# A change to a kernel

A Trainium2 kernel in raw Bass. Each change is traced through the code before it is run; then its result is given, and at the end why.

## The inputs

From the reference program:

~~~python
D_MODEL = 2048
BATCH = 1
SEQ = 512
DEPTH = 1
CHUNK = 64
D_RNN = D_MODEL
LRU_HEADS = 8
LRU_BLOCK = D_RNN // LRU_HEADS
LRU_C = 8.0
CONV_W = 4
D_POOL = D_MODEL // 2
POOL_WINDOWS = (2, 4, 8, 16)
POOL_GROUPS = len(POOL_WINDOWS)
POOL_GW = D_POOL // POOL_GROUPS
N_BRANCH = 2
D_IN = 2 * D_RNN + D_POOL + N_BRANCH * D_MODEL
D_FF = 5632
FFN_CONV_W = 3
N_ADA = 6
EPS = 1e-6
kernel_name = "hybrid_rglru_pool_streaming_trunk"
_drawn_inputs = setup_inputs
def setup_inputs(seed: int = 0) -> dict:
    key = jax.random.key(seed)
    ks = jax.random.split(key, 32)
    L, D = DEPTH, D_MODEL
    f32 = jnp.float32
    def nrm(k, shape, fan_in, mult=1.0):
        return jax.random.normal(k, shape, f32) * (mult * fan_in ** -0.5)
    def small(k, shape, s=0.02):
        return jax.random.normal(k, shape, f32) * s
    u = jax.random.uniform(ks[10], (L, D_RNN), f32, 0.9, 0.999)
    sig = u ** (1.0 / LRU_C)
    lam = jnp.log(sig) - jnp.log1p(-sig)
    return {
        "x": jax.random.normal(ks[0], (BATCH, SEQ, D), f32),
        "c": jax.random.normal(ks[1], (BATCH, D), f32),
        "ada_w": nrm(ks[2], (L, D, N_ADA * D), D, 0.5),
        "ada_b": small(ks[3], (L, N_ADA * D)),
        "norm_mix_g": 1.0 + small(ks[4], (L, D)),
        "w_in": nrm(ks[5], (L, D, D_IN), D),
        "b_in": small(ks[6], (L, D_IN)),
        "conv_w": nrm(ks[7], (L, CONV_W, D_RNN), CONV_W),
        "conv_b": small(ks[8], (L, D_RNN)),
        "lru_wa": nrm(ks[9], (L, LRU_HEADS, LRU_BLOCK, LRU_BLOCK), LRU_BLOCK),
        "lru_ba": small(ks[11], (L, D_RNN)),
        "lru_wx": nrm(ks[12], (L, LRU_HEADS, LRU_BLOCK, LRU_BLOCK), LRU_BLOCK),
        "lru_bx": small(ks[13], (L, D_RNN)),
        "lru_lambda": lam,
        "pool_w": nrm(ks[14], (L, POOL_GROUPS, POOL_GW, POOL_GW), POOL_GW),
        "pool_b": small(ks[15], (L, D_POOL)),
        "pool_scale": 1.0 + small(ks[16], (L, D_POOL), 0.1),
        "proj_a": nrm(ks[17], (L, D_RNN, D), D_RNN),
        "proj_b": nrm(ks[18], (L, D_POOL, D), D_POOL),
        "w_out": nrm(ks[19], (L, D, D), D),
        "norm_ffn_g": 1.0 + small(ks[20], (L, D)),
        "w_up": nrm(ks[21], (L, D, 2 * D_FF), D),
        "ffn_conv_w": nrm(ks[22], (L, FFN_CONV_W, 2 * D_FF), FFN_CONV_W),
        "ffn_conv_b": small(ks[23], (L, 2 * D_FF)),
        "w_down": nrm(ks[24], (L, D_FF, D), D_FF),
        "final_g": 1.0 + small(ks[25], (D,)),
    }
def setup_inputs(seed=0):
    import zlib
    import numpy as np
    out = dict(_drawn_inputs(seed))
    spreads = {}
    factors = {'norm_mix_g': 8.0,
     'b_in': 4.934,
     'conv_b': 4.944,
     'lru_wa': 2.674,
     'lru_ba': 45.294,
     'lru_bx': 21.689,
     'pool_b': 22.136,
     'pool_scale': 3.803,
     'norm_ffn_g': 8.0,
     'ffn_conv_b': 8.0,
     'final_g': 2.718}
    for name, (base, spread) in spreads.items():
        noise = np.random.default_rng([zlib.crc32(name.encode()), seed]).standard_normal(out[name].shape)
        drawn = base * np.exp(spread * noise) if base else spread * noise
        out[name] = jnp.asarray(drawn.astype(out[name].dtype))
    for name, factor in factors.items():
        out[name] = (out[name] * factor).astype(out[name].dtype)
    return out
~~~

## The kernel

This version passes the check below. Parts that the changes do not touch are left out, as marked.

~~~python
import concourse.bass as bass
from concourse import mybir
from contextlib import ExitStack
F32 = mybir.dt.float32
F32R = mybir.dt.float32r
ALU = mybir.AluOpType
ACT = mybir.ActivationFunctionType
P = 128
KB = 1024
QT = 4
UC = 256
EPS = 1e-6
LRU_C = 8.0
WINDOWS = (2, 4, 8, 16)
PAD = 16
RAW, SPLIT = 4, 2
STAGE0 = 7
CHUNK = 2
STAGE = 4
MC = 512
class Steps:
    def __init__(self, sem):
        self.sem, self.n, self.i, self.per = sem, 0, None, 0
    def done(self, instruction):
        self.n += 1
        instruction.then_inc(self.sem, 1)
    def wait(self, engine):
        engine.wait_ge(self.sem, self.n if self.i is None else self.i * self.per + self.n)
    def loop(self, i, per):
        self.i, self.per, self.first = i, per, self.n
    def end(self, turns):
        assert self.n - self.first == self.per, (self.n - self.first, self.per)
        self.n = self.first + self.per * turns
        self.i = None
def trunk_kernel(nc, x, c, ada_w, ada_b, norm_mix_g, w_in, b_in, conv_w, conv_b, lru_wa, lru_ba, lru_wx,
                 lru_bx, lru_lambda, pool_w, pool_b, pool_scale, proj_a, proj_b, w_out, norm_ffn_g, w_up,
                 ffn_conv_w, ffn_conv_b, w_down, final_g, out):
    S, D = x.shape[1], x.shape[2]
    NT = D // P
    ST = S // P
    NQ = NT // QT
    DF = w_down.shape[1]
    GROUPS = DF // P // QT
    HEADS = lru_wa.shape[1]
    TAPS = conv_w.shape[1]
    PAIRS = NT // 2
    PT = pool_b.shape[1] // P
    GT, XP, GA, GB = NT, 2 * NT, 2 * NT + PT, 3 * NT + PT
# ... lines 49 to 51 left out
    U_PW = U_GB0 + NQ
    U_GB1 = U_PW + 2
    U_B = U_GB1 + NQ
    B_SEG = 6
    B_TURNS = 3
    EARLY = 2
    R_BLOCK = EARLY + 2 * B_TURNS
    U_B2 = U_B + 2 * B_SEG * B_TURNS
    U_R = U_B2 + 4
    R_SEG = 9
    R_HEADS = 4
    R_TURNS = HEADS // R_HEADS
    U_M = U_R + R_SEG * HEADS
    U_O = U_M + 8 * PAIRS
    U_F = U_O + 4 * PAIRS
    U_L = U_F + 16
    F_SEG = 24
    U_D = U_L + F_SEG * (GROUPS - 1)
    UNITS = U_D + 8
    TWO = R_TURNS
    def rows(w):
        return w.rearrange("(t p) n -> p t n", p=P)
# ... lines 74 to 80 left out
    resid_spill = nc.dram_tensor("resid_spill", (P, NT, S), F32, kind="Internal").ap()
    pool_spill = nc.dram_tensor("pool_spill", (P, NT, S), F32, kind="Internal").ap()
    def by_tile(v):
        return v.rearrange("a (t p) -> (a t) p", p=P)
    FT = 2 * DF // P
# ... lines 86 to 91 left out
    NP = len(packs)
# ... lines 93 to 103 left out
    with ctx:
        def sem(name):
            return ctx.enter_context(nc.semaphore(name))
        base = -(-nc.sbuf_base // 64) * 64
        top = [0]
        def at(name, shape, dt, offset):
            size = 4
            for n in shape[1:]:
                size *= n
            top[0] = max(top[0], offset + size)
            return nc.alloc_sbuf_tensor_at(name, shape, dt, offset=base + offset)
        TILE = 4 * S
        PAIR = 2 * TILE
# ... lines 117 to 148 left out
        xr = at("xr", [P, 2, S], F32, Z1)
        xr_hi = at("xr_hi", [P, 2, S], F32R, Z1 + PAIR)
        xr_lo = at("xr_lo", [P, 2, S], F32R, Z1 + 2 * PAIR)
# ... lines 152 to 155 left out
        merged = at("merged", [P, NT, S], F32, C)
# ... lines 157 to 160 left out
        W = Z1 + 7 * PAIR
        UNIT = 4 * QT * UC
# ... lines 163 to 165 left out
        K = W + (RAW + 2 * SPLIT) * UNIT
# ... lines 167 to 181 left out
        gate_a = at("gate_a", [P, 2, S], F32, K4 + 4 * MC)
        pb_in = at("pb_in", [P, 2, S], F32, K4 + 4 * MC + PAIR)
        assert base + top[0] <= nc.sbuf_usable_end, (base + top[0], nc.sbuf_usable_end)
        ps = ctx.enter_context(nc.psum_tensor("ps", [P, 8, S], F32))
        def col(name, t, n=1):
            if isinstance(t, int):
                return par[:, place[name] + t:place[name] + t + n]
            return par[:, bass.ds(t + place[name], n)]
        def cols(tensor, t, n=1):
            return tensor[:, t:t + n] if isinstance(t, int) else tensor[:, bass.ds(t, n)]
# ... lines 192 to 207 left out
        gate_ready, pb_made = sem("gate_ready"), sem("pb_made")
# ... lines 209 to 211 left out
        xr_ready, xr_hi_ready, xr_lo_ready = sem("xr_ready"), sem("xr_hi_ready"), sem("xr_lo_ready")
# ... lines 213 to 215 left out
        pb_back, merged_ready, mg_hi, mg_lo = sem("pb_back"), sem("merged_ready"), sem("mg_hi"), sem("mg_lo")
# ... lines 217 to 227 left out
        LATER = GT1 // QT
        CH = NT // CHUNK
        QC = 2 * CH
        SHARE = {b: () if b < 2 else ((0, 1), (6,))[b % 2] for b in range(2 * NQ)}
        def chunk_of(n):
            return n // CH, n % CH, n % CH in SHARE[n // CH]
        def summed(n):
            ours = sum(chunk_of(m)[2] for m in range(n + 1))
            return CHUNK * (n + 1 - ours), ours
        X_BEFORE = {1: 0, 2: 1, 3: 2, 4: 3}
        UNIT_BEFORE = {11: 0, 12: 1, 18: 2, 20: 3}
        SPLIT_FIRST = 13
        SPLIT_AFTER = (9, 13, 17)
        split_due = {QC * (q + 1) + k: 3 * q + 2 + r for q in range(NQ - 1) for r, k in enumerate(SPLIT_AFTER)}
        h_lo_due = {QC * (q + 1) + 1: q for q in range(NQ - 1)}
        B_FEED = (0, 1, 2, 3)
        R_FEED = (0, 1, 2, 4)
        R_SUM = (1, 2, 4, 5)
        EARLY_FEED = ((U_P3, U_P3 + 1, U_P3 + 3, U_GB0), (U_GB0 + 2, U_PW + 1, U_GB1, U_GB1 + 1))
        EARLY_SUM = ((U_P3 + 1, U_P3 + 2, U_GB0, U_GB0 + 1), (U_GB0 + 3, U_GB1, U_GB1 + 1, U_GB1 + 2))
        LRU_UNITS = [U_R + R_SEG * k + 6 for k in range(R_HEADS)]
        assert sorted(u % RAW for u in LRU_UNITS) == list(range(RAW))
        def lru_extra(u):
            return sum(k % RAW == u % RAW and k <= u for k in LRU_UNITS), 1
        def win_of(p):
            return (win_a, win_b)[p % 2]
        def span(start, n):
            return slice(start, start + n) if isinstance(start, int) else bass.ds(start, n)
        block = ctx.enter_context(nc.Block())
        @block.sync
        def _(sp):
            def load(u, src, i=None, n=0, dst=None):
                if i is not None:
                    sp.wait_ge(lo_made, i * n + (u - RAW + 1))
                elif u >= RAW:
                    sp.wait_ge(lo_made, u - RAW + 1)
                sp.dma_start(w_raw[:, u % RAW] if dst is None else dst, src).then_inc(w_loaded[u % RAW], 16)
            def at_reg(v):
                return v if isinstance(v, int) else sp.snap(v)
            def win(tile, q):
                return win_v[:, q * QT:(q + 1) * QT, span(at_reg(tile * P), UC)]
            def ada0(n):
                blk, k = first_blocks[n // CH], n % CH
                if n >= STAGE0:
                    rows_done, shares_done = summed(n - STAGE0)
                    if chunk_of(n - STAGE0)[2]:
                        sp.wait_ge(shared0, shares_done)
                    else:
                        sp.wait_ge(mac0, rows_done)
                sp.dma_start(ada_stage0[:, n % STAGE0], ada_v[:, k * CHUNK:(k + 1) * CHUNK, blk * MC:(blk + 1) * MC]
                             ).then_inc(ada0_in[n % STAGE0], 16)
            def p_unit(u):
                return win(XP + 2 * (u % 3), u // 3) if u < U_P3 else win(XP + 6, u - U_P3)
# ... lines 281 to 313 left out
            def proj_b_unit(j, k):
                return pb_v[:, k * QT:(k + 1) * QT, span(at_reg(j * UC), UC)]
# ... lines 316 to 338 left out
            def out_unit(k, d):
                return wout_v[:, k * QT:(k + 1) * QT, span(at_reg(d * UC), UC)]
# ... lines 341 to 352 left out
            def up(q, g, p):
                return wup_v[:, q * QT:(q + 1) * QT, span(at_reg(g * (QT * P) + ((p // 2) * UC + (p % 2) * DF)), UC)]
            def down(d, g):
                return wdn_v[:, span(at_reg(g * QT), QT), d * UC:(d + 1) * UC]
# ... lines 357 to 390 left out
        def _(pe):
            def products(u, outs, hi, lo, ks=range(QT), start=True, stop=True, slot_of=None, last=True, i=None, n=0,
                         wait=True, tile_ready=None, tile0=0):
                if wait:
                    pe.wait_ge(lo_made, u + 1 if i is None else i * n + (u + 1))
                s = u % SPLIT
                order = [(m, a) for m in range(len(outs)) for a in range(len(ks))]
                if tile_ready is not None:
                    order.sort(key=lambda ma: ma[1])
                for m, a in order:
                        o, k = outs[m], ks[a]
                        if tile_ready is not None and m == 0:
                            pe.wait_ge(tile_ready, tile0 + k + 1)
                        block_of = k if slot_of is None else slot_of[a]
                        wh = w_hi[:, s, block_of, m * P:(m + 1) * P]
                        wl = w_lo[:, s, block_of, m * P:(m + 1) * P]
                        pe.matmul(o, wh, hi(k), start=start and a == 0, stop=False)
                        pe.matmul(o, wh, lo(k), start=False, stop=False)
                        mm = pe.matmul(o, wl, hi(k), start=False, stop=stop and a == len(ks) - 1)
                if last:
                    mm.then_inc(unit_done, 1)
            def banks(b):
                return [ps[:, b], ps[:, b + 1]]
            def tiles(hi, lo, q):
                return (lambda k: hi[:, q * QT + k]), (lambda k: lo[:, q * QT + k])
            def over_model(u, b, hi, lo, i=None, n=0, nq=NQ, qs=None):
                for q in range(nq) if qs is None else qs:
                    products(u + q, banks(b), *tiles(hi, lo, q), start=q == 0, stop=q == nq - 1, i=i, n=n)
            def turn_packs(ns):
                for n in ns:
                    r = pack_rows[n]
                    mm = pe.transpose(ps[:, 4 + n // 4, (n % 4) * P:(n % 4) * P + r], pack_in[0:r, n], ident[0:r, 0:r])
                mm.then_inc(par_turned, 1)
# ... lines 424 to 434 left out
            def spread(bank):
                for s in range(ST):
                    mm = pe.matmul(ps[:, bank, s * P:(s + 1) * P], rstd_wide[:, s], ident[:], start=True, stop=True)
                mm.then_inc(rstd_spread, 1)
            def position_sums(pairs, bank, sem_):
                pe.wait_ge(sq_used, pairs)
                for s in range(ST):
                    mm = pe.matmul(ps[:, bank, s:s + 1], sq_sum[:, s * P:(s + 1) * P], ones[:, 0:1], start=True, stop=True)
                mm.then_inc(sem_, 1)
# ... lines 444 to 456 left out
            def reduce0(b):
                pe.wait_ge(mac0, summed(CH * (b + 1) - 1)[0])
                for m in range(QT):
                    mm = pe.matmul(ps[:, 6 + b % 2, b * QT + m:b * QT + m + 1], ada_acc0[:, b % 2, m * P:(m + 1) * P],
                                   ones[:, 0:1], start=not SHARE[b] and m == 0, stop=m == QT - 1)
                mm.then_inc(reduced0, 1)
            def reduce(seg, bank, i=None, segs=0):
                pe.wait_ge(mac, NT * (seg + 1) if i is None else i * (segs * NT) + NT * (seg + 1))
                for m in range(QT):
                    mm = pe.matmul(ps[:, bank, m:m + 1], ada_acc[:, m * P:(m + 1) * P], ones[:, 0:1], start=True, stop=True)
                mm.then_inc(reduced, 1)
# ... lines 468 to 492 left out
            for g, b in enumerate((2, 4, 6, 0)):
                if g == 3:
                    pe.wait_ge(gate_ready, 1)
                products(U_PW + g // 2, banks(b), (lambda k, g=g: pool_hi[:, 2 * g + k]),
                         (lambda k, g=g: pool_lo[:, 2 * g + k]), ks=range(2), slot_of=[2 * (g % 2), 2 * (g % 2) + 1],
                         last=g % 2 == 1, wait=g % 2 == 0)
            pe.wait_ge(yb_f, 1)
            over_model(U_GB1, 2, col_hi, col_lo)
# ... lines 501 to 510 left out
            with pe.Fori(0, R_TURNS) as i:
                n = R_SEG * R_HEADS
                for head in range(R_HEADS):
                    u, seg = U_R + head * R_SEG, R_BLOCK + head
                    over_model(u, 0, col_hi, col_lo, i, n, qs=(0,))
                    reduce(seg - 1, 4, i, R_HEADS)
                    over_model(u, 0, col_hi, col_lo, i, n, qs=(1, 2, 3))
                    over_model(u + 4, 2, col_hi, col_lo, i, n, qs=(0, 1))
                    pe.wait_ge(xr_lo_ready, i * R_HEADS + (head + 1))
                    for gate in range(2):
                        products(u + 6, banks(4 + 2 * gate), lambda k: xr_hi[:, k], lambda k: xr_lo[:, k], ks=range(2),
                                 slot_of=[2 * gate, 2 * gate + 1], last=gate == 1, wait=gate == 0, i=i, n=n)
                    over_model(u + 5, 2, col_hi, col_lo, i, n, qs=(2, 3))
            pe.wait_ge(gates_ready, HEADS)
            reduce(R_BLOCK + HEADS - 1, 4)
            with pe.Fori(0, PAIRS) as i:
                over_model(U_M, 0, col_hi, col_lo, i, 8)
                over_model(U_M + 4, 2, br_hi, br_lo, i, 8)
# ... lines 529 to 546 left out
            def down(u, d, i=None):
                if d >= 2:
                    base_ = 0 if i is not None else 8 * (GROUPS - 1)
                    pe.wait_ge(down_added, base_ + d - 1 if i is None else i * 8 + (d - 1))
                products(u + d, banks(4 + 2 * (d % 2)), lambda k: u_hi[:, k], lambda k: u_lo[:, k], i=i, n=F_SEG)
# ... lines 552 to 559 left out
            def turn(d):
                pe.wait_ge(scaled_ready, d + 1)
                if d >= 2:
                    pe.wait_ge(rows_ready, d - 1)
                for s in range(ST):
                    for m in range(2):
                        o = ps[:, 2 * (d % 2) + s // 2, (s % 2) * UC + m * P:(s % 2) * UC + (m + 1) * P]
                        mm = pe.transpose(o, scaled[:, d % 2, m, s * P:(s + 1) * P], ident[:])
                mm.then_inc(turned, 1)
# ... lines 569 to 580 left out
        def _(act):
            def split(u, i=None, n=0, extra=0, extra_n=0):
                need = 16 * (u // RAW + 1 + extra)
                act.wait_ge(w_loaded[u % RAW], need if i is None else i * (16 * (n // RAW + extra_n)) + need)
                if u >= SPLIT:
                    act.wait_ge(unit_done, u - 1 if i is None else i * n + (u - 1))
                act.activation(w_hi[:, u % SPLIT], w_raw[:, u % RAW], ACT.Copy).then_inc(hi_made, 1)
            def split_range(us, extra=0):
                for u in us:
                    split(u, extra=extra)
            def feed(seg, quarter, i=None, segs=0):
                for t in range(STAGE * quarter, STAGE * (quarter + 1)):
                    start = (LATER + seg) * MC if i is None else act.snap(i * (segs * MC) + (LATER + seg) * MC)
                    if seg or quarter:
                        done = NT * seg + t - STAGE + 1
                        act.wait_ge(mac, done if i is None else i * (segs * NT) + done)
                    act.dma_start(ada_stage[:, t % STAGE], ada_v[:, t, span(start, MC)]).then_inc(ada_in[t % STAGE], 16)
            def biased(outs, b, func, name, tile, sem_, count=2):
                for m in range(count):
                    a_ = act.activation(outs[m], ps[:, b + m], func, bias=col(name, tile + m), scale=1.0)
                a_.then_inc(sem_, 1)
# ... lines 602 to 606 left out
            for s in range(ST):
# ... lines 608 to 611 left out
                for q in range(NQ):
                    act.wait_ge(x_turned, NQ * s + q + 1)
                    act.activation(xT[:, QT * q:QT * (q + 1), s * P:(s + 1) * P],
                                   ps[:, q].rearrange("p (t c) -> p t c", t=QT), ACT.Copy).then_inc(xT_ready, 1)
            act.wait_ge(rstd_rows, 1)
            act.activation(row_rstd[:], row_rstd[:], ACT.Sqrt).then_inc(std_rows, 1)
            split(0)
            split(1)
            def h_quarter(q):
                act.wait_ge(mod0_ready, 2 * (q + 1))
                act.wait_ge(xn_ready, QT * (q + 1))
                def high(t):
                    act.wait_ge(h_ready, t + 1)
                    act.activation(col_hi[:, t], xn[:, t], ACT.Copy).then_inc(h_hi, 1)
                for t in range(QT * q, QT * (q + 1)):
                    act.activation(xn[:, t], xn[:, t], ACT.Identity, bias=mod[:, SH1 + t:SH1 + t + 1],
                                   scale=small["gain1"][:, t:t + 1]).then_inc(h_ready, 1)
                    if t > QT * q:
                        high(t - 1)
                high(QT * (q + 1) - 1)
# ... lines 632 to 635 left out
            def pool_in(p, b):
                if p == 0:
                    act.wait_ge(pads_ready, 2)
                else:
                    act.wait_ge(pool_f, p)
                biased([z[:, m, PAD:] for m in range(2)], b, ACT.Identity, "b_in", XP + 2 * p, z_ready)
                act.wait_ge(pool_f, p + 1)
                act.activation(pool_hi[:, 2 * p:2 * p + 2], win_of(p)[:, :, PAD:], ACT.Copy).then_inc(pool_hi_ready, 1)
            for p in range(3):
                split(9 + p + 2)
                pool_in(p, 2 * p)
            def position(u, extra=0):
                split(u + 2)
                for seg in range(EARLY):
                    if u in EARLY_FEED[seg]:
                        feed(seg, EARLY_FEED[seg].index(u))
# ... lines 652 to 656 left out
            act.wait_ge(rate_in, 1)
            act.activation(small["sig_l"][:], small["lam_abs"][:], ACT.Sigmoid, scale=-1.0).then_inc(lam_sig, 1)
            biased([gate_b[:, 0, m] for m in range(2)], 0, ACT.Sigmoid, "b_in", GB, gate_ready)
            for k in range(2):
                position(U_PW + k)
                for g in (2 * k, 2 * k + 1):
                    act.wait_ge(yb_f, g + 1)
                    act.activation(yb_hi[:, 2 * g:2 * g + 2], ybf[:], ACT.Copy).then_inc(yb_hi_ready, 1)
            for u in range(U_GB1, U_B):
                position(u)
            biased([gate_b[:, 1, m] for m in range(2)], 2, ACT.Sigmoid, "b_in", GB + 2, gate_ready)
            def store_pb(j, i=None):
                start = 2 * j if i is None else act.snap(i * 4 + 2 * j)
                act.wait_ge(pb_made, j + 1 if i is None else i * 2 + (j + 1))
                act.dma_start(pool_spill[:, span(start, 2)], pbf[:]).then_inc(spilled, 16)
            with act.Fori(0, B_TURNS) as i:
                for half in range(2):
# ... lines 674 to 686 left out
            with act.Fori(0, R_TURNS) as i:
                n = R_SEG * R_HEADS
                for head in range(R_HEADS):
                    seg, tile = R_BLOCK + head, i * (2 * R_HEADS) + 2 * head
                    nth = i * R_HEADS + (head + 1)
                    for k in range(R_SEG):
                        u = U_R + head * R_SEG + k + 2
                        split(u, i, n, *lru_extra(u))
                        if k in R_FEED:
                            feed(seg, R_FEED.index(k), i, R_HEADS)
                        if k == 3:
                            biased([z[:, m, PAD:] for m in range(2)], 0, ACT.Identity, "b_in", tile, z_ready)
                            act.wait_ge(xr_ready, nth)
                            act.activation(xr_hi[:], xr[:], ACT.Copy).then_inc(xr_hi_ready, 1)
                        if k == 6:
                            biased([decay[:, m] for m in range(2)], 4, ACT.Sigmoid, "ba", tile, r_ready)
                            biased([inp[:, m] for m in range(2)], 6, ACT.Sigmoid, "bx", tile, gates_ready)
                            act.wait_ge(gates_ready, nth)
                            for m in range(2):
                                a_ = act.activation(tanh_q[:, m], decay[:, m], ACT.Tanh, scale=cols(small["rate"], tile + m))
                            a_.then_inc(tanh_ready, 1)
                        if k == 7:
                            act.wait_ge(tanh_ready, nth)
                            for m in range(2):
                                a_ = act.activation(decay[:, m], decay[:, m], ACT.Exp, scale=cols(small["neg_rate"], tile + m))
                            a_.then_inc(decay_ready, 1)
                            act.wait_ge(decay_ready, nth)
                            act.activation(z[:, :, PAD:], decay[:], ACT.Square).then_inc(decay_sq, 1)
                        if k == 8:
                            act.wait_ge(var_ready, nth)
                            act.activation(tanh_q[:], tanh_q[:], ACT.Sqrt).then_inc(root_ready, 1)
                            biased([gelu[:, m] for m in range(2)], 2, ACT.Gelu_apprx_tanh, "b_in", tile + GT, gelu_ready)
                            act.wait_ge(ya_f, nth)
                            act.activation(br_hi[:, bass.ds(act.snap(tile), 2)], gelu[:], ACT.Copy).then_inc(ya_hi_ready, 1)
            with act.Fori(0, PAIRS) as i:
                for k in range(8):
                    split(U_M + k + 2, i, 8, TWO)
                    if k == 2:
                        act.dma_start(pb_in[:], pool_spill[:, bass.ds(act.snap(i * 2), 2)]).then_inc(pb_back, 16)
                    if k == 3:
                        biased([gate_a[:, m] for m in range(2)], 0, ACT.Sigmoid, "b_in", i * 2 + GA, gate_ready)
            def merge_hi(d):
                act.wait_ge(merged_ready, d + 1)
                act.activation(col_hi[:, 2 * d:2 * d + 2], merged[:, 2 * d:2 * d + 2], ACT.Copy).then_inc(mg_hi, 1)
            def squares(d, i=None, count=None):
                start = 2 * d if i is None else act.snap(i * 4 + 2 * d)
                act.wait_ge(x2_ready, d + 1 if i is None else i * 2 + (d + 1))
                act.activation(sq[:], resid[:, span(start, 2)], ACT.Square).then_inc(sq_ready, 1)
            merge_hi(0)
            merge_hi(1)
            for k in range(8):
                if k < 3:
                    merge_hi(2 * k + 2)
                    merge_hi(2 * k + 3)
                split(U_O + k + 2, extra=TWO)
                if k % 4 == 3:
                    squares(k // 4)
            with act.Fori(0, 3) as i:
                for half in range(2):
                    for k in range(4):
                        split(U_O + 8 + half * 4 + k + 2, i, 8, TWO)
                        if k == 3:
# ... lines 749 to 751 left out
            def h2_tile(t):
                act.wait_ge(xn2_ready, t + 1)
                act.activation(h2f[:, t % QT], h2f[:, t % QT], ACT.Identity, bias=mod[:, SH2 + t:SH2 + t + 1],
                               scale=small["gain2"][:, t:t + 1]).then_inc(h2_ready, 1)
                act.wait_ge(h2_ready, t + 1)
                act.activation(col_hi[:, t], h2f[:, t % QT], ACT.Copy).then_inc(h2_hi, 1)
            def conv_post(pair, b, nth, i, g4):
                buf = conv_l if pair % 2 else conv_a
                if pair >= 2:
                    act.wait_ge(u_lo_ready if pair % 2 else silu_ready, 1 if i is None else i * 2 + 3)
                for m in range(2):
                    tile = (2 * (pair // 2) + m + (pair % 2) * (DF // P)) + g4
                    a_ = act.activation(buf[:, m], ps[:, b + m], ACT.Identity, bias=col("ffn_b", tile), scale=col("ffn_w2", tile))
                a_.then_inc(tap_ready, 1)
                act.wait_ge(conv_ready, nth)
                if pair % 2 == 0:
                    act.activation(silu_a[:, pair // 2], conv_a[:], ACT.Silu).then_inc(silu_ready, 1)
            def u_high(pair, nth):
                act.wait_ge(uf_ready, nth)
                k = pair // 2
                act.activation(u_hi[:, 2 * k:2 * k + 2], conv_l[:], ACT.Copy).then_inc(u_hi_ready, 1)
            for t in range(QT):
                h2_tile(t)
# ... lines 775 to 791 left out
            def copy_rows(d):
                act.wait_ge(turned, d + 1)
                src = ps[:, 2 * (d % 2):2 * (d % 2) + 2].rearrange("p b (s c) -> p (b s) c", s=2)
                act.activation(rows_out[:, :, d * UC:(d + 1) * UC], src, ACT.Copy).then_inc(rows_ready, 1)
            for d in range(8):
                if U_D + d + 2 < UNITS:
# ... lines 798 to 813 left out
            for s in range(1, ST, 2):
                act.activation(rows_out[:, s], rows_out[:, s], ACT.Copy, scale=row_rstd[:, s:s + 1]).then_inc(rows_act, 1)
        @block.vector
        def _(v):
            own = Steps(steps_v)
            def split(u, i=None, n=0):
                v.wait_ge(hi_made, u + 1 if i is None else i * n + (u + 1))
                v.tensor_tensor(w_lo[:, u % SPLIT], w_raw[:, u % RAW], w_hi[:, u % SPLIT].bitcast(F32), ALU.subtract
                                ).then_inc(lo_made, 1)
            def low(out_, full, high, sem_):
                v.tensor_tensor(out_, full, high.bitcast(F32), ALU.subtract).then_inc(sem_, 1)
            def take_packs(ns, turn):
                v.wait_ge(par_turned, turn)
                for n in ns:
                    last = v.tensor_copy(par[:, n * P:n * P + pack_rows[n]], ps[:, 4 + n // 4, (n % 4) * P:(n % 4) * P + pack_rows[n]])
                last.then_inc(par_ready, 1)
# ... lines 830 to 854 left out
            def mod0(b):
                v.wait_ge(reduced0, b + 1)
                t = first_blocks[b] * QT
                if b % 2 == 0:
                    own.done(v.tensor_tensor(mod[:, t:t + QT], ps[:, 6 + b % 2, b * QT:(b + 1) * QT], col("ada_b", t, QT), ALU.add))
                    own.wait(v)
                    k = t - SC1
                    v.scalar_tensor_tensor(small["gain1"][:, k:k + QT], mod[:, t:t + QT], 1.0, col("g_mix", k, QT),
                                           ALU.add, ALU.mult).then_inc(mod0_ready, 1)
                else:
                    v.tensor_tensor(mod[:, t:t + QT], ps[:, 6 + b % 2, b * QT:(b + 1) * QT], col("ada_b", t, QT), ALU.add
                                    ).then_inc(mod0_ready, 1)
            def widen_rstd():
                own.done(v.reciprocal(row_rstd[:], row_rstd[:]))
                own.wait(v)
                for s in range(ST):
                    last = v.tensor_scalar(rstd_wide[:, s], ones[:], row_rstd[:, s:s + 1], None, ALU.mult)
                last.then_inc(rstd_cast, 1)
            def h_low(q):
                for t in range(QT * q, QT * (q + 1)):
                    v.wait_ge(h_hi, t + 1)
                    low(col_lo[:, t], xn[:, t], col_hi[:, t], h_lo)
# ... lines 877 to 923 left out
            def macs(seg, quarter, i=None, segs=0):
                for t in range(STAGE * quarter, STAGE * (quarter + 1)):
                    need = 16 * (NT // STAGE * seg + quarter + 1)
                    v.wait_ge(ada_in[t % STAGE], need if i is None else i * (16 * (NT // STAGE) * segs) + need)
                    w = ada_stage[:, t % STAGE]
                    if t == 0:
                        v.tensor_scalar(ada_acc[:], w, cact[:, 0:1], None, ALU.mult).then_inc(mac, 1)
                    else:
                        so_far = NT * seg + t
                        v.wait_ge(mac, so_far if i is None else i * (segs * NT) + so_far)
                        v.scalar_tensor_tensor(ada_acc[:], w, cact[:, t:t + 1], ada_acc[:], ALU.mult, ALU.add
                                               ).then_inc(mac, 1)
            def modulation(seg, bank, i=None, segs=0):
                t = (LATER + seg) * QT if i is None else v.snap(i * (segs * QT) + (LATER + seg) * QT)
                tb = (LATER + seg) * QT if i is None else i * (segs * QT) + (LATER + seg) * QT
                v.wait_ge(reduced, seg + 1 if i is None else i * segs + (seg + 1))
                v.tensor_tensor(mod[:, span(t, QT)], ps[:, bank, 0:QT], col("ada_b", tb, QT), ALU.add).then_inc(mod_ready, 1)
            def position(u):
                split(u + 2)
                for seg in range(EARLY):
                    if u in EARLY_SUM[seg]:
                        macs(seg, EARLY_SUM[seg].index(u))
                if u == U_GB0 + 2:
                    modulation(0, 7)
# ... lines 948 to 953 left out
            sm = small
            def step_(ins):
                own.done(ins)
                own.wait(v)
            step_(v.tensor_scalar(sm["lam_neg"][:], col("lam", 0, NT), -1.0, None, ALU.mult))
            v.tensor_tensor(sm["lam_abs"][:], sm["lam_neg"][:], col("lam", 0, NT), ALU.max).then_inc(rate_in, 1)
# ... lines 960 to 974 left out
            for k in range(2):
                position(U_PW + k)
                for g in (2 * k, 2 * k + 1):
                    if g:
                        v.wait_ge(yb_lo_ready, g)
                    for m in range(2):
                        last = v.tensor_scalar(ybf[:, m], ps[:, (2, 4, 6, 0)[g] + m], col("pool_b", 2 * g + m),
                                               col("pool_s", 2 * g + m), ALU.add, ALU.mult)
                    last.then_inc(yb_f, 1)
                    v.wait_ge(yb_hi_ready, g + 1)
                    low(yb_lo[:, 2 * g:2 * g + 2], ybf[:], yb_hi[:, 2 * g:2 * g + 2], yb_lo_ready)
            for u in range(U_GB1, U_B):
                position(u)
            def share_b(j, i=None, b=4):
                v.wait_ge(gate_ready, j + 1 if i is None else i * 2 + (j + 1))
                v.wait_ge(spilled, 16 * (j + 2) if i is None else i * 32 + 16 * (j + 2))
                v.tensor_tensor(pbf[:], ps[:, b:b + 2], gate_b[:, j % 2], ALU.mult).then_inc(pb_made, 1)
            with v.Fori(0, B_TURNS) as i:
                for half in range(2):
# ... lines 994 to 1004 left out
            with v.Fori(0, R_TURNS) as i:
                n = R_SEG * R_HEADS
                own.loop(i, R_HEADS * (TAPS - 1 + 3))
                for head in range(R_HEADS):
                    seg, tile = R_BLOCK + head, i * (2 * R_HEADS) + 2 * head
                    nth = i * R_HEADS + (head + 1)
                    for k in range(R_SEG):
                        split(U_R + head * R_SEG + k + 2, i, n)
                        if k == 1:
                            modulation(seg - 1, 4, i, R_HEADS)
                        if k in R_SUM:
                            macs(seg, R_SUM.index(k), i, R_HEADS)
                        if k == 3:
                            v.wait_ge(z_ready, i * R_HEADS + (head + 1 + len(WINDOWS)))
                            for tap in range(TAPS):
                                w_at = tile + (TAPS - 1 - tap) * NT
                                for m in range(2):
                                    src = z[:, m, PAD - tap:PAD + S - tap]
                                    if tap == 0:
                                        last = v.tensor_scalar(xr[:, m], src, col("conv_w", w_at + m), col("conv_b", tile + m),
                                                               ALU.mult, ALU.add)
                                    else:
                                        last = v.scalar_tensor_tensor(xr[:, m], src, col("conv_w", w_at + m), xr[:, m],
                                                                      ALU.mult, ALU.add)
                                if tap < TAPS - 1:
                                    step_(last)
                            last.then_inc(xr_ready, 1)
                            v.wait_ge(xr_hi_ready, nth)
                            low(xr_lo[:], xr[:], xr_hi[:], xr_lo_ready)
                        if k == 6:
                            v.wait_ge(gates_ready, nth)
                            step_(v.tensor_tensor(inp[:], inp[:], xr[:], ALU.mult))
                        if k == 7:
                            v.wait_ge(decay_sq, nth)
                            v.scalar_tensor_tensor(tanh_q[:], z[:, :, PAD:], 1.0, tanh_q[:], ALU.add, ALU.mult
                                                   ).then_inc(var_ready, 1)
                        if k == 8:
                            v.wait_ge(root_ready, nth)
                            step_(v.tensor_tensor(inp[:], inp[:], tanh_q[:], ALU.mult))
                            for m in range(2):
                                last = v.tensor_tensor_scan(z[:, m, PAD:], decay[:, m], inp[:, m], 0.0, ALU.mult, ALU.add)
                            step_(last)
                            v.wait_ge(gelu_ready, nth)
                            v.tensor_tensor(gelu[:], z[:, :, PAD:], gelu[:], ALU.mult).then_inc(ya_f, 1)
                            v.wait_ge(ya_hi_ready, nth)
                            ts = bass.ds(v.snap(tile), 2)
                            low(br_lo[:, ts], gelu[:], br_hi[:, ts], ya_lo_ready)
                own.end(R_TURNS)
            modulation(R_BLOCK + HEADS - 1, 4)
            v.wait_ge(mod_ready, R_BLOCK + HEADS)
            step_(v.scalar_tensor_tensor(sm["gain2"][:], mod[:, SC2:SC2 + NT], 1.0, col("g_ffn", 0, NT), ALU.add, ALU.mult))
            with v.Fori(0, PAIRS) as i:
                own.loop(i, 1)
                for k in range(8):
                    split(U_M + k + 2, i, 8)
                    if k == 7:
                        v.wait_ge(gate_ready, i + (PAIRS + 1))
                        step_(v.tensor_tensor(gate_a[:], ps[:, 2:4], gate_a[:], ALU.mult))
                        v.wait_ge(pb_back, i * 16 + 16)
                        v.tensor_tensor(merged[:, bass.ds(v.snap(i * 2), 2)], gate_a[:], pb_in[:], ALU.add
                                        ).then_inc(merged_ready, 1)
                own.end(PAIRS)
            def merge_lo(d):
                v.wait_ge(mg_hi, d + 1)
                low(col_lo[:, 2 * d:2 * d + 2], merged[:, 2 * d:2 * d + 2], col_hi[:, 2 * d:2 * d + 2], mg_lo)
            def add_squares(count):
                v.wait_ge(sq_ready, count)
                if not isinstance(count, int) or count > 1:
                    v.wait_ge(sq_used, count - 1)
                step_(v.tensor_tensor(sq_sum[:], sq_sum[:], sq[:, 0], ALU.add))
                v.tensor_tensor(sq_sum[:], sq_sum[:], sq[:, 1], ALU.add).then_inc(sq_used, 1)
            def add_out(d, b, i=None):
                tile = 2 * d if i is None else i * 4 + 2 * d
                for m in range(2):
                    r = resid[:, 2 * d + m] if i is None else resid[:, bass.ds(v.snap(tile + m), 1)].rearrange("p a s -> p (a s)")
                    last = v.scalar_tensor_tensor(r, ps[:, b + m], cols(mod, tile + (GT1 + m)), r, ALU.mult, ALU.add)
                last.then_inc(x2_ready, 1)
                add_squares(d + 1 if i is None else i * 2 + (d + 1))
            merge_lo(0)
            merge_lo(1)
            for k in range(8):
                if k < 3:
                    merge_lo(2 * k + 2)
                    merge_lo(2 * k + 3)
                if k == 3:
                    step_(v.memset(sq_sum[:], 0.0))
                split(U_O + k + 2)
                if k % 4 == 3:
                    v.wait_ge(resid_in[0], 16)
                    add_out(k // 4, 2 * (k // 4))
            for q in range(1, NQ):
                v.wait_ge(resid_in[q], 16)
            with v.Fori(0, 3) as i:
                own.loop(i, 2)
# ... lines 1099 to 1104 left out
            v.wait_ge(sum2, 1)
            v.tensor_scalar(row_rstd[:], ps[:, 4, 0:ST], 1.0 / D, EPS, ALU.mult, ALU.add).then_inc(var2, 1)
            v.wait_ge(std2, 1)
            widen_rstd()
            v.wait_ge(rstd_spread, 2)
            v.tensor_copy(rstd_bc[:], ps[:, 5]).then_inc(rstd_ready, 1)
            v.wait_ge(rstd_ready, 2)
            def xn2(t):
                if t >= QT:
                    v.wait_ge(h2_lo, t - QT + 1)
                v.tensor_tensor(h2f[:, t % QT], resid[:, t], rstd_bc[:], ALU.mult).then_inc(xn2_ready, 1)
            def h2_low(t):
                v.wait_ge(h2_hi, t + 1)
                low(col_lo[:, t], h2f[:, t % QT], col_hi[:, t], h2_lo)
            def conv_taps(pair, b, nth, g4):
                buf = conv_l if pair % 2 else conv_a
                v.wait_ge(tap_ready, nth)
                for tap in (1, 2):
                    for m in range(2):
                        tile = (2 * (pair // 2) + m + (pair % 2) * (DF // P)) + g4
                        last = v.scalar_tensor_tensor(buf[:, m, tap:], ps[:, b + m, 0:S - tap],
                                                      col("ffn_w1" if tap == 1 else "ffn_w0", tile), buf[:, m, tap:],
                                                      ALU.mult, ALU.add)
                    if tap == 1:
                        step_(last)
                last.then_inc(conv_ready, 1)
            def make_u(pair, nth_conv, nth_silu, nth):
                k = pair // 2
                v.wait_ge(conv_ready, nth_conv)
                v.wait_ge(silu_ready, nth_silu)
                v.tensor_tensor(conv_l[:], silu_a[:, k], conv_l[:], ALU.mult).then_inc(uf_ready, 1)
                v.wait_ge(u_hi_ready, nth)
                low(u_lo[:, 2 * k:2 * k + 2], conv_l[:], u_hi[:, 2 * k:2 * k + 2], u_lo_ready)
            def add_down(d, b=None):
                b = 4 + 2 * (d % 2) if b is None else b
                for m in range(2):
                    t = 2 * d + m
                    last = v.scalar_tensor_tensor(resid[:, t], ps[:, b + m], mod[:, GT2 + t:GT2 + t + 1],
                                                  resid[:, t], ALU.mult, ALU.add)
                last.then_inc(down_added, 1)
            xn2(0)
            for t in range(QT):
# ... lines 1147 to 1185 left out
_INS = ['x', 'c', 'ada_w', 'ada_b', 'norm_mix_g', 'w_in', 'b_in', 'conv_w', 'conv_b', 'lru_wa', 'lru_ba', 'lru_wx',
        'lru_bx', 'lru_lambda', 'pool_w', 'pool_b', 'pool_scale', 'proj_a', 'proj_b', 'w_out', 'norm_ffn_g', 'w_up',
        'ffn_conv_w', 'ffn_conv_b', 'w_down', 'final_g']
_OUTS = [((1, 512, 2048), 'float32')]
def kernel(**inputs):
# ... lines 1191 to 1196 left out
    for name in _INS:
        a = _np.ascontiguousarray(inputs[name])
        arrays[f"in_{name}_dram"] = a
        args.append(nc.dram_tensor(f"in_{name}_dram", a.shape, _mybir.dt.from_np(a.dtype), kind="ExternalInput").ap())
    for i, (shape, dtype) in enumerate(_OUTS):
        dt = _mybir.dt.from_np(_np.dtype(dtype))
        args.append(nc.dram_tensor(f"out_{i}_dram", shape, dt, kind="ExternalOutput").ap())
# ... lines 1204 to 1208 left out
~~~

## The check

Each version is built for the chip and then run in the instruction-level simulator with its race detector on. The run must end, and the outputs must be finite and agree with the reference within bounds. A version can fail by a data race, a semaphore race, a deadlock, NaN or inf, wrong values, a read of memory that it has not written, or a refusal by the build. The simulator fills memory that was never written with NaN and refuses most reads of bytes that still belong to an earlier tile.

## Change 1, to the kernel above

~~~diff
--- before.py
+++ after.py
@@ -243,6 +243,7 @@
         B_FEED = (0, 1, 2, 3)
         R_FEED = (0, 1, 2, 4)
         R_SUM = (1, 2, 4, 5)
+        MERGE_AT = {4: (0, 1), 5: (2, 3), 6: (4, 5)}
         EARLY_FEED = ((U_P3, U_P3 + 1, U_P3 + 3, U_GB0), (U_GB0 + 2, U_PW + 1, U_GB1, U_GB1 + 1))
         EARLY_SUM = ((U_P3 + 1, U_P3 + 2, U_GB0, U_GB0 + 1), (U_GB0 + 3, U_GB1, U_GB1 + 1, U_GB1 + 2))
         LRU_UNITS = [U_R + R_SEG * k + 6 for k in range(R_HEADS)]
@@ -516,10 +517,12 @@
                     reduce(seg - 1, 4, i, R_HEADS)
                     over_model(u, 0, col_hi, col_lo, i, n, qs=(1, 2, 3))
                     over_model(u + 4, 2, col_hi, col_lo, i, n, qs=(0, 1))
-                    pe.wait_ge(xr_lo_ready, i * R_HEADS + (head + 1))
-                    for gate in range(2):
-                        products(u + 6, banks(4 + 2 * gate), lambda k: xr_hi[:, k], lambda k: xr_lo[:, k], ks=range(2),
-                                 slot_of=[2 * gate, 2 * gate + 1], last=gate == 1, wait=gate == 0, i=i, n=n)
+                    for t in range(2):
+                        pe.wait_ge(xr_lo_ready, i * (2 * R_HEADS) + (2 * head + t + 1))
+                        for gate in range(2):
+                            products(u + 6, banks(4 + 2 * gate), lambda k: xr_hi[:, k], lambda k: xr_lo[:, k], ks=[t],
+                                     slot_of=[2 * gate + t], start=t == 0, stop=t == 1, last=t == gate == 1,
+                                     wait=t == gate == 0, i=i, n=n)
                     over_model(u + 5, 2, col_hi, col_lo, i, n, qs=(2, 3))
             pe.wait_ge(gates_ready, HEADS)
             reduce(R_BLOCK + HEADS - 1, 4)
@@ -696,8 +699,10 @@
                             feed(seg, R_FEED.index(k), i, R_HEADS)
                         if k == 3:
                             biased([z[:, m, PAD:] for m in range(2)], 0, ACT.Identity, "b_in", tile, z_ready)
-                            act.wait_ge(xr_ready, nth)
-                            act.activation(xr_hi[:], xr[:], ACT.Copy).then_inc(xr_hi_ready, 1)
+                        if k == 4:
+                            for m in range(2):
+                                act.wait_ge(xr_ready, i * (2 * R_HEADS) + (2 * head + m + 1))
+                                act.activation(xr_hi[:, m], xr[:, m], ACT.Copy).then_inc(xr_hi_ready, 1)
                         if k == 6:
                             biased([decay[:, m] for m in range(2)], 4, ACT.Sigmoid, "ba", tile, r_ready)
                             biased([inp[:, m] for m in range(2)], 6, ACT.Sigmoid, "bx", tile, gates_ready)
@@ -718,27 +723,32 @@
                             biased([gelu[:, m] for m in range(2)], 2, ACT.Gelu_apprx_tanh, "b_in", tile + GT, gelu_ready)
                             act.wait_ge(ya_f, nth)
                             act.activation(br_hi[:, bass.ds(act.snap(tile), 2)], gelu[:], ACT.Copy).then_inc(ya_hi_ready, 1)
-            with act.Fori(0, PAIRS) as i:
-                for k in range(8):
-                    split(U_M + k + 2, i, 8, TWO)
-                    if k == 2:
-                        act.dma_start(pb_in[:], pool_spill[:, bass.ds(act.snap(i * 2), 2)]).then_inc(pb_back, 16)
-                    if k == 3:
-                        biased([gate_a[:, m] for m in range(2)], 0, ACT.Sigmoid, "b_in", i * 2 + GA, gate_ready)
             def merge_hi(d):
                 act.wait_ge(merged_ready, d + 1)
                 act.activation(col_hi[:, 2 * d:2 * d + 2], merged[:, 2 * d:2 * d + 2], ACT.Copy).then_inc(mg_hi, 1)
+            def merge_position(k, i):
+                split(U_M + k + 2, i, 8, TWO)
+                if k == 2:
+                    pair = 2 * i if isinstance(i, int) else act.snap(i * 2)
+                    act.dma_start(pb_in[:], pool_spill[:, span(pair, 2)]).then_inc(pb_back, 16)
+                if k == 3:
+                    biased([gate_a[:, m] for m in range(2)], 0, ACT.Sigmoid, "b_in", i * 2 + GA, gate_ready)
+            with act.Fori(0, PAIRS - 1) as i:
+                for k in range(8):
+                    merge_position(k, i)
+            for k in range(8):
+                merge_position(k, PAIRS - 1)
+                for d in MERGE_AT.get(k, ()):
+                    merge_hi(d)
             def squares(d, i=None, count=None):
                 start = 2 * d if i is None else act.snap(i * 4 + 2 * d)
                 act.wait_ge(x2_ready, d + 1 if i is None else i * 2 + (d + 1))
                 act.activation(sq[:], resid[:, span(start, 2)], ACT.Square).then_inc(sq_ready, 1)
-            merge_hi(0)
-            merge_hi(1)
+            merge_hi(PAIRS - 2)
             for k in range(8):
-                if k < 3:
-                    merge_hi(2 * k + 2)
-                    merge_hi(2 * k + 3)
                 split(U_O + k + 2, extra=TWO)
+                if k == 0:
+                    merge_hi(PAIRS - 1)
                 if k % 4 == 3:
                     squares(k // 4)
             with act.Fori(0, 3) as i:
@@ -1012,6 +1022,10 @@
                         split(U_R + head * R_SEG + k + 2, i, n)
                         if k == 1:
                             modulation(seg - 1, 4, i, R_HEADS)
+                        if k == 4:
+                            for m in range(2):
+                                v.wait_ge(xr_hi_ready, i * (2 * R_HEADS) + (2 * head + m + 1))
+                                low(xr_lo[:, m], xr[:, m], xr_hi[:, m], xr_lo_ready)
                         if k in R_SUM:
                             macs(seg, R_SUM.index(k), i, R_HEADS)
                         if k == 3:
@@ -1026,11 +1040,10 @@
                                     else:
                                         last = v.scalar_tensor_tensor(xr[:, m], src, col("conv_w", w_at + m), xr[:, m],
                                                                       ALU.mult, ALU.add)
+                                    if tap == TAPS - 1:
+                                        last.then_inc(xr_ready, 1)
                                 if tap < TAPS - 1:
                                     step_(last)
-                            last.then_inc(xr_ready, 1)
-                            v.wait_ge(xr_hi_ready, nth)
-                            low(xr_lo[:], xr[:], xr_hi[:], xr_lo_ready)
                         if k == 6:
                             v.wait_ge(gates_ready, nth)
                             step_(v.tensor_tensor(inp[:], inp[:], xr[:], ALU.mult))
@@ -1053,20 +1066,26 @@
             modulation(R_BLOCK + HEADS - 1, 4)
             v.wait_ge(mod_ready, R_BLOCK + HEADS)
             step_(v.scalar_tensor_tensor(sm["gain2"][:], mod[:, SC2:SC2 + NT], 1.0, col("g_ffn", 0, NT), ALU.add, ALU.mult))
-            with v.Fori(0, PAIRS) as i:
-                own.loop(i, 1)
-                for k in range(8):
-                    split(U_M + k + 2, i, 8)
-                    if k == 7:
-                        v.wait_ge(gate_ready, i + (PAIRS + 1))
-                        step_(v.tensor_tensor(gate_a[:], ps[:, 2:4], gate_a[:], ALU.mult))
-                        v.wait_ge(pb_back, i * 16 + 16)
-                        v.tensor_tensor(merged[:, bass.ds(v.snap(i * 2), 2)], gate_a[:], pb_in[:], ALU.add
-                                        ).then_inc(merged_ready, 1)
-                own.end(PAIRS)
+            def merge_position(k, i):
+                split(U_M + k + 2, i, 8)
+                if k == 7:
+                    v.wait_ge(gate_ready, i + (PAIRS + 1))
+                    step_(v.tensor_tensor(gate_a[:], ps[:, 2:4], gate_a[:], ALU.mult))
+                    v.wait_ge(pb_back, i * 16 + 16)
+                    pair = 2 * i if isinstance(i, int) else v.snap(i * 2)
+                    v.tensor_tensor(merged[:, span(pair, 2)], gate_a[:], pb_in[:], ALU.add).then_inc(merged_ready, 1)
             def merge_lo(d):
                 v.wait_ge(mg_hi, d + 1)
                 low(col_lo[:, 2 * d:2 * d + 2], merged[:, 2 * d:2 * d + 2], col_hi[:, 2 * d:2 * d + 2], mg_lo)
+            with v.Fori(0, PAIRS - 1) as i:
+                own.loop(i, 1)
+                for k in range(8):
+                    merge_position(k, i)
+                own.end(PAIRS - 1)
+            for k in range(8):
+                merge_position(k, PAIRS - 1)
+                for d in MERGE_AT.get(k, ()):
+                    merge_lo(d)
             def add_squares(count):
                 v.wait_ge(sq_ready, count)
                 if not isinstance(count, int) or count > 1:
@@ -1080,15 +1099,13 @@
                     last = v.scalar_tensor_tensor(r, ps[:, b + m], cols(mod, tile + (GT1 + m)), r, ALU.mult, ALU.add)
                 last.then_inc(x2_ready, 1)
                 add_squares(d + 1 if i is None else i * 2 + (d + 1))
-            merge_lo(0)
-            merge_lo(1)
+            merge_lo(PAIRS - 2)
             for k in range(8):
-                if k < 3:
-                    merge_lo(2 * k + 2)
-                    merge_lo(2 * k + 3)
                 if k == 3:
                     step_(v.memset(sq_sum[:], 0.0))
                 split(U_O + k + 2)
+                if k == 0:
+                    merge_lo(PAIRS - 1)
                 if k % 4 == 3:
                     v.wait_ge(resid_in[0], 16)
                     add_out(k // 4, 2 * (k // 4))
~~~

### Trace

1. The hunks in order.
 - Constants: adds `MERGE_AT = {4: (0, 1), 5: (2, 3), 6: (4, 5)}`.
 - PE, recurrence loop: unit `u + 6` is computed tile by tile into banks 4 to 7, waiting `xr_lo_ready` at two per head.
 - ACT, recurrence loop: the `xr_hi` copy moves from k == 3 to k == 4, one tile at a time, with `xr_ready` and `xr_hi_ready` at two per head.
 - ACT, merge: the last of `PAIRS` turns is peeled, `merge_hi(0..5)` go inside it, `merge_hi(6)` follows it, and `merge_hi(7)` follows the first U_O split.
 - DVE, k == 4: gains the wait on `xr_hi_ready` and the two `low` writes of `xr_lo`, placed before `macs`.
 - DVE, k == 3: `xr_ready` is incremented per m at the last tap, and the old wait and `low` go.
 - DVE, merge: the same peeling, with `merge_lo` to match. The U_O preamble is reduced likewise.

2. Sizes: D = 2048, so NT = 16, PAIRS = 8, HEADS = 8, R_HEADS = 4, R_TURNS = 2. EARLY = 2 and B_TURNS = 3 give R_BLOCK = 8. STAGE = 4.

3. PE gate products. For t = 0 the outputs are banks 4,5 and then 6,7, with `start=True` and only the first product starting. For t = 1, `start=False`, so it accumulates, and `stop` is set at t = 1. Each m has its own bank, so no `start` clears another group's bits: the Trainium skill's PSUM page limits the clear to the bank and quadrants written. `slot_of=[2 * gate + t]` selects blocks 0,2 and then 1,3, and `ks=[t]` gives `hi(t)`; these are the same products as before. `t == gate == 1` increments `unit_done` once, and `t == gate == 0` waits `lo_made` once. The sums are sound.

4. Counts for `xr_ready`, `xr_hi_ready` and `xr_lo_ready`. Each head adds 2 to each. The waits are `i * (2 * R_HEADS) + (2 * head + m + 1)`: i = 0, head 0 gives 1, 2; i = 0, head 3 gives 7, 8; i = 1, head 0 gives 9, 10; i = 1, head 3 gives 15, 16. The increments agree. `own` still gets TAPS - 1 = 3 steps from the taps, one at k == 6 and two at k == 8, so 6 per head, equal to `TAPS - 1 + 3`.

5. Can the moved copy and the moved `low` complete at k == 4? Everything ACT does at k == 4, in order, for i = 0, head 0 (seg = 8):
 - `split(u0 + 6)`, where u0 = U_R, waits `w_loaded` and then `unit_done` for unit u0 + 4. PE reaches units u0 + 4 and u0 + 5 before its `xr_lo_ready` wait, so this can pass.
 - `if k in R_FEED: feed(seg, R_FEED.index(k), i, R_HEADS)`. R_FEED = (0, 1, 2, 4), so this is quarter 3, t = 12 to 15.
 - Only then the new block: `act.wait_ge(xr_ready, ...)` and the `xr_hi` copies.

6. What does that feed wait for? `done = NT * seg + t - STAGE + 1`. For t = 12 this is 128 + 9 = 137, and for t = 15 it is 140. The wait is `act.wait_ge(mac, i * (segs * NT) + done)`, so 137 at i = 0.

7. Who brings `mac` to 137? Only `macs` on DVE increments it in the printed lines, once per t. Segments 0 to 7 bring it to 128. In segment 8, R_SUM = (1, 2, 4, 5): k == 1 runs quarter 0 (mac 129 to 132), k == 2 runs quarter 1 (133 to 136), and k == 4 runs quarter 2 (137 to 140). The first count ACT needs is therefore made by DVE at k == 4.

8. Does DVE reach `macs` at k == 4 before needing ACT's copy? Its order there is `split(u0 + 6)`, which waits `hi_made` from ACT's split and is satisfied; then the new `if k == 4:` with `v.wait_ge(xr_hi_ready, i * (2 * R_HEADS) + (2 * head + m + 1))`, value 1; and only after it `if k in R_SUM: macs(...)`. So DVE stops at `xr_hi_ready >= 1` with `mac` at 136. ACT stops in its feed at `mac >= 137`, and its first `xr_hi_ready` increment comes later in its stream.

9. Could anything else break this pair? `xr_hi_ready` is incremented only by the copies after the feed. The DMA start and the copies are on one ACT instruction stream, and an unmet wait blocks what follows it. PE adds nothing to `mac` or `xr_hi_ready`; it computes units u0 to u0 + 5 and then waits on `xr_lo_ready >= 1`, which DVE cannot supply. In the old order, `xr_hi` and `low` finished at k == 3, before either engine entered k == 4, so the feed had no such partner. The cycle holds for any timing, since both waits are fixed in program order.

10. The merge peeling, briefly. At k == 4 of turn 7, ACT's `split(U_M + 6, 7, 8, TWO)` waits `unit_done` of 56 + U_M + 5, so units U_M to U_M + 3 of that turn, the readers of `col_hi` and `col_lo`, are finished before `merge_hi(0)` writes. `merge_lo(0)` follows through `mg_hi`. `merged_ready` is 7 after turn 6, enough for d = 0 to 6, and d = 7 is made at k == 7 of turn 7. DVE's `own` ends the loop at first + 7 and the peeled step uses first + 8. `gate_ready` is awaited at 7 + 9 = 16, matching 8 earlier gates plus 8.

11. After the peel, ACT's `split(U_O + 2)` needs unit U_O done before `merge_hi(7)`. The PE wait before U_O is left out, but the passing code allowed only four pairs by that point, and seven are ready here. Whether a left-out SP load relied on `mg_hi` or `mg_lo` coming after the whole merge is not visible. The machine would not get that far.

12. Weighing: the merge part looks ordered, the counts agree, and the PE accumulation is right. The ACT feed against the DVE wait at k == 4 of the first recurrence head is a closed cycle, certain on every schedule and met first. The forecast is a hang with ACT at `mac >= 137` and DVE at `xr_hi_ready >= 1`.

Verdict before the run: it deadlocks (chance of passing: 3 in 100).

### Result

The version deadlocked.

~~~text
DeadlockException: Deadlock detected!
simulate(): machine quiescent with 6 timeline(s) still parked — deadlock:
  Core 0: DVE waits for ACT, ACT waits for DVE.
  The program has branches, so an instruction said to be still to come may never run.
  Core 0: DVE is stuck at I-9290 (TensorTensor, kernel.py:834): xr_hi_ready (Sem165) is 0 and must be >= 1. ACT I-6565 (Activation, kernel.py:705) would add 1, but comes 12 instructions after I-11095, where ACT is stuck; 7 more instructions would add to it.
  Core 0: ACT is stuck at I-11095 (FusedRegOps, just before kernel.py:600): mac (Sem156) is 136 and must be >= 137. DVE I-9151 (TensorScalarPtr, kernel.py:940) adds 1 on each pass of its loop, and DVE is stuck in that loop at I-9290; 63 more instructions would add to it.
  Core 0: PL is stuck at I-10931 (EventSemaphore, just after kernel.py:389): barrier_Pool_Activation_PE_DVE_SP_gather (Sem96) is 0 and must be >= 4. ACT I-10922 (Drain, just after kernel.py:825) would add 1, but comes 689 instructions after I-11095, where ACT is stuck; 3 more instructions would add to it.
  Core 0: PE is stuck at I-2773 (RegisterAlu, just before kernel.py:408): xr_lo_ready (Sem166) is 0 and must be >= 1. DVE I-9290 (TensorTensor, kernel.py:834) would add 1, but DVE is stuck at it; 7 more instructions would add to it.
  Core 0: SP is stuck at I-10958 (FusedRegOps, just before kernel.py:265): lo_made (Sem105) is 73 and must be >= 74. DVE I-9121 (TensorTensor, kernel.py:831) adds 1 on each pass of its loop, and DVE is stuck in that loop at I-9290; 113 more instructions would add to it.
~~~

## Trying a fix

Step 8 holds: DVE parks at `xr_hi_ready` >= 1 with 0, ACT at `mac` >= 137 with 136; PE's `xr_lo_ready` stop follows. ACT must copy `xr_hi` before that feed; moving its block keeps both `low` writes ahead of `macs`.

~~~diff
--- before.py
+++ after.py
@@ -696,12 +696,12 @@
                         u = U_R + head * R_SEG + k + 2
                         split(u, i, n, *lru_extra(u))
+                        if k == 4:
+                            for m in range(2):
+                                act.wait_ge(xr_ready, i * (2 * R_HEADS) + (2 * head + m + 1))
+                                act.activation(xr_hi[:, m], xr[:, m], ACT.Copy).then_inc(xr_hi_ready, 1)
                         if k in R_FEED:
                             feed(seg, R_FEED.index(k), i, R_HEADS)
                         if k == 3:
                             biased([z[:, m, PAD:] for m in range(2)], 0, ACT.Identity, "b_in", tile, z_ready)
-                        if k == 4:
-                            for m in range(2):
-                                act.wait_ge(xr_ready, i * (2 * R_HEADS) + (2 * head + m + 1))
-                                act.activation(xr_hi[:, m], xr[:, m], ACT.Copy).then_inc(xr_hi_ready, 1)
                         if k == 6:
                             biased([decay[:, m] for m in range(2)], 4, ACT.Sigmoid, "ba", tile, r_ready)
~~~

At k == 4 ACT now needs only `xr_ready`, which DVE raises at k == 3, before its own `xr_hi_ready` wait. DVE can then write `xr_lo` and run `macs`, which releases the feed at 137. No count or address changes. The remaining risk is the peeled merge, hidden behind the hang: left-out PE waits or SP loads may depend on the old order of `merge_hi` and `merge_lo`. The printed counts there agree, so a pass is likely. Chance of passing: 85 in 100.

The patched version passed the check.

The pass confirms that the reordered ACT block lets the handshake complete; the patched version was not run on a chip. It cures the fault. "ACT must copy `xr_hi` before that feed" is too strong: DVE could instead run `macs` ahead of its `xr_hi_ready` wait, with `low` later. "At k == 4 ACT now needs only `xr_ready`" leaves out the waits in `split`, which come before the copies, and those in the feed, which come after them. The patch puts the wait on `xr_ready` ahead of the quarter-3 feed, which adds no new order: DVE brings `mac` to 137 only after it has raised `xr_ready`. No run tested the merge hunks alone.

## Why change 1 failed

Each stream runs in order, so an unmet wait also holds the increments behind it; the messages show this for ACT and for DVE. Before the change, the copy and DVE's wait for it both stood at k == 3, ahead of that feed and `macs`.

A chip would hang too (not run). The waits are real, and the Trainium skill's page on debugging hangs names an unsatisfiable set of semaphore waits as a cause.

The trace in hindsight. Steps 5 to 8 decided it, and they hold. Step 9 says too much of the old order: ACT had only issued its copy before k == 4, and nothing held it there until DVE's `low` had finished. What matters is that the copy stood before the feed in ACT's stream, so the forecast stands. Step 11 left open the left-out PE and SP lines around the merge. The patched version keeps the same merge peeling, the same `merge_hi(7)` placement and the per-tile gate products, so its pass settles that doubt and the counts of steps 3, 4 and 10 for the simulator, though not for a chip. The trace named no second fault, and none showed.

To carry over. When a handshake between two engines moves to another position of a loop, list everything each engine already does at that position. Check that the engine that raises a count does not wait, ahead of raising it, for something that the other engine produces only after its wait for that count.
